# A change to a kernel

A Trainium2 kernel in Tile. Each change is traced through the code before it is run; then its result is given, and at the end why.

## The inputs

From the reference program:

~~~python
D_MODEL = 1024
BATCH = 1
SEQ = 256
DEPTH = 2
N_EVEN = (DEPTH + 1) // 2
N_ODD = DEPTH // 2
EPS = 1e-6
CONF_WIDTH = D_MODEL // 2
CONF_KERNEL = 31
LRU_WIDTH = D_MODEL // 2
LRU_HEADS = 8
LRU_HEAD_DIM = LRU_WIDTH // LRU_HEADS
LRU_CONV = 4
LRU_C = 8.0
AB_IN = 2 * CONF_WIDTH + 2 * LRU_WIDTH
AB_OUT = CONF_WIDTH + LRU_WIDTH
ML_HEADS = 8
ML_V_DIM = D_MODEL
ML_HEAD_V = ML_V_DIM // ML_HEADS
ML_HEAD_QK = ML_HEAD_V // 2
ML_QK_DIM = ML_HEADS * ML_HEAD_QK
ML_CHUNK = 64
ML_IN = 2 * ML_QK_DIM + 2 * ML_V_DIM + 2 * ML_HEADS
D_FF = int(math.ceil(8 * D_MODEL / 3 / 256)) * 256
GRID_W = 64
CTX_LEN = 256
N_Q_HEADS = 8
N_KV_HEADS = 2
GQA_GROUP = N_Q_HEADS // N_KV_HEADS
HEAD_DIM = 64
WINDOW = 128
ATT_BLOCK = 128
ROPE_BASE = 10000.0
Q_DIM = N_Q_HEADS * HEAD_DIM
KV_DIM = N_KV_HEADS * HEAD_DIM
SG_GROUPS = 8
SG_HEAD = 64
SG_WIDTH = SG_GROUPS * SG_HEAD
SG_CHUNK = 128
EVEN_IN = Q_DIM + 2 * KV_DIM + 2 * SG_WIDTH
EVEN_MIX = Q_DIM + SG_WIDTH
CONV_WIDTH = D_MODEL
def setup_inputs(seed=0):
    out = dict(first_inputs(seed))
    for name, value in second_inputs(seed + 1).items():
        if name != "x":
            out[name + "_2"] = value
    return out
def setup_inputs(seed=0):
    import zlib
    import numpy as np
    out = dict(_drawn_inputs(seed))
    spreads = {}
    factors = {'lru_b_a': 8.0,
     'lru_b_x': 8.0,
     'ctx_2': 6.314,
     'c_ctx_2': 2.826,
     'b_ada_2': 2.928,
     'g_norm2_2': 3.016,
     'attn_sink_2': 8.0,
     'g_sgu_2': 6.092,
     'b_spatial_2': 6.629,
     'b_router_group_2': 8.0,
     'b_router_expert_2': 8.0}
    for name, (base, spread) in spreads.items():
        noise = np.random.default_rng([zlib.crc32(name.encode()), seed]).standard_normal(out[name].shape)
        drawn = base * np.exp(spread * noise) if base else spread * noise
        out[name] = __import__('jax').numpy.asarray(drawn.astype(out[name].dtype))
    for name, factor in factors.items():
        out[name] = (out[name] * factor).astype(out[name].dtype)
    return out
~~~

## The kernel

This version passes the check below. Parts that the changes do not touch are left out, as marked.

~~~python
from contextlib import ExitStack, contextmanager
import numpy as np
import concourse.bass as bass
import concourse.tile as tile
from concourse import mybir
from concourse._compat import with_exitstack
from concourse.bass import ds
F32 = mybir.dt.float32
F32R = mybir.dt.float32r
U32 = mybir.dt.uint32
AF = mybir.ActivationFunctionType
ALU = mybir.AluOpType
AX = mybir.AxisListType
PSUM = bass.MemoryType.PSUM
S = 256
D = 1024
DFF = 2816
EPS = 1e-6
NEXP = 32
# ... lines 20 to 26 stand in the diff
LAST = 3
def chunks(w):
    f = w.shape[1]
    a = w.reshape(8, 128, f // 128, 128).transpose(2, 1, 0, 3)
    return [a[i].reshape(128, 1024) for i in range(f // 128)]
def krows(w):
    return [w[i * 128:(i + 1) * 128] for i in range(w.shape[0] // 128)]
def halves(w):
    r = []
    for h in range(2):
        for i in range(0, w.shape[0], 256):
            a = w[i:i + 256, 512 * h:512 * h + 512]
            r.append(a.reshape(2, 128, 512).transpose(1, 0, 2).reshape(128, 1024))
    return r
# ... lines 41 to 52 left out
for _name, _w in [
    ("ident", 128), ("mlmask", 256), ("ma", 128), ("mb", 128), ("rc", 256), ("rs", 256), ("perm", 128),
# ... lines 55 to 61 left out
def consts():
    f = np.float32
    c = np.zeros((128, NCST), f)
# ... lines 65 to 78 left out
    ang = np.concatenate([ar, ar, ac, ac], axis=1).T
    put("rc", np.tile(np.cos(ang.astype(np.float64)), (2, 1)))
    put("rs", np.tile(np.sin(ang.astype(np.float64)), (2, 1)))
    p = np.zeros((128, 128), f)
# ... lines 83 to 91 left out
def host_layout(inp):
# ... lines 93 to 95 left out
    st = []
    w = g["ab_w_in"][0]
    ch = chunks(w)
    st += [ch[j] for p in range(4) for j in (4 + p, p)]
    st += [ch[j] for p in range(4) for j in (12 + p, 8 + p)]
    kr = krows(g["ab_w_out"][0])
    st += kr[4:] + kr[:4]
    def ffn(l):
        a, b, c = chunks(g["ffn_w_gate"][l]), chunks(g["ffn_w_up"][l]), krows(g["ffn_w_down"][l])
        r = []
        for i in range(0, 22, 2):
            r += a[i:i + 2] + b[i:i + 2]
            if i:
                r += c[i - 2:i]
# ... lines 110 to 122 stand in the diff
    w = chunks(g["w_in_odd_2"][0])
    st += [w[j] for p in range(8) for j in (8 + p, 16 + p, p)]
# ... lines 125 to 132 stand in the diff
    def put(name, v):
        o, w = PCOLS[name]
        pc[:, o:o + w] = v
    def col(v):
        return np.asarray(v).reshape(-1, 128).T
    put("g_mix", col(g["pre_mix_g"]))
    put("g_ffn", col(g["pre_ffn_g"]))
    put("ab_b", col(g["ab_b_in"]))
    put("cconv_b", col(g["conf_conv_b"]))
# ... lines 142 to 147 left out
    put("lconv_w", g["lru_conv_w"][0].reshape(4, 4, 128).transpose(2, 1, 0).reshape(128, 16))
    put("cconv_w", g["conf_conv_w"][0].reshape(31, 4, 128).transpose(2, 1, 0).reshape(128, 124))
    put("ml_qkb", col(g["ml_b_in"][0, :1024]))
    gb = np.zeros((128, 1), f)
    gb[0:8, 0] = g["ml_b_in"][0, 3072:3080]
    gb[32:40, 0] = g["ml_b_in"][0, 3080:3088]
    put("ml_gb", gb)
    put("g_n1", col(g["g_norm1_2"]))
    put("g_n2", col(g["g_norm2_2"]))
    put("oconv_w", g["conv_w_2"][0].reshape(3, 8, 128).transpose(2, 1, 0).reshape(128, 24))
    put("bada", col(g["b_ada_2"]))
    put("bsp", g["b_spatial_2"][0].T)
    rb = np.zeros((128, 2), f)
# ... lines 161 to 166 left out
    br = np.zeros((11, 1024), f)
# ... lines 168 to 172 left out
    br[7] = g["g_final_2"]
    br[9], br[10] = g["c_2"][0], g["c_ctx_2"]
    br[8, :512] = g["g_sgu_2"][0]
    out["brow"] = br
    def bd(w):
        r = np.zeros((128, 4, 128), f)
        for h in range(8):
            o = 64 * (h % 2)
# ... lines 181 to 191 stand in the diff
    out["cst"] = consts()
    out["x"] = np.ascontiguousarray(g["x"][0])
    out["ctxt"] = np.ascontiguousarray(g["ctx_2"][0])
    out["wg"] = np.ascontiguousarray(g["w_gate_2"])
    out["wu"] = np.ascontiguousarray(g["w_up_2"])
    out["wd"] = np.ascontiguousarray(g["w_down_2"])
    return out
class K:
    def __init__(self, ctx, tc, A, out):
        self.ctx, self.tc, self.A, self.out = ctx, tc, A, out
        nc = self.nc = tc.nc
        self.const = ctx.enter_context(tc.tile_pool(name="const", bufs=1))
        self.sm = ctx.enter_context(tc.tile_pool(name="sm", bufs=4))
        self.brp = ctx.enter_context(tc.tile_pool(name="brp", bufs=2))
        self.wk = ctx.enter_context(tc.tile_pool(name="wk", bufs=2))
        self.taps = {}
        c = self.const
        self.x = c.tile([128, 2, D], F32, name="x")
        for t in range(2):
            nc.sync.dma_start(self.x[:, t], A["x"][128 * t:128 * t + 128])
        self.pc = c.tile([128, NPC], F32, name="pc")
        nc.scalar.dma_start(self.pc, A["pcol"])
        self.cst = c.tile([128, NCST], F32, name="cst")
        nc.scalar.dma_start(self.cst, A["cst"])
# ... lines 216 to 218 left out
        self.n_w = 0
# ... lines 220 to 223 left out
    def splitting(self):
        with self.tc.tile_pool(name="sp", bufs=SPB) as self.sp:
            yield
    @contextmanager
    def banks(self, **n):
        with ExitStack() as es:
            for name, k in n.items():
                setattr(self, name, es.enter_context(self.tc.tile_pool(name=name, bufs=k, space=PSUM)))
            yield
# ... lines 233 to 238 left out
    def slot(self):
# ... lines 240 to 242 left out
        for pool, b in self.rings:
            if i < b:
                return pool.tile([128, WT], F32, name="w")
# ... lines 246 to 252 left out
    def brow(self, name, n=D):
        t = self.brp.tile([128, D], F32, name="brow")
        i = BROW[name]
        self.nc.scalar.dma_start(t[:, :n], self.A["brow"][i:i + 1, :n].to_broadcast([128, n]))
        return t
    def next_w(self):
        i = self.n_w
        self.n_w += 1
        if i % 2 == 0:
            self.cur_w = self.slot()
            self.nc.sync.dma_start(self.cur_w, self.A["wst"][i // 2])
        return self.split(self.cur_w[:, (i % 2) * 1024:(i % 2) * 1024 + 1024])
    def split(self, w):
        n = w.shape[-1]
        hi = self.sp.tile([128, n], F32R, name="hi")
        lo = self.sp.tile([128, n], F32R, name="lo")
        self.nc.scalar.activation(hi, w, AF.Copy)
        self.nc.vector.tensor_sub(lo, w, hi.bitcast(F32))
        return hi, lo
    def split_to(self, hi, lo, v, eng=None):
        if eng == "v":
            self.nc.vector.tensor_copy(hi, v)
        else:
            self.nc.scalar.activation(hi, v, AF.Copy)
        self.nc.vector.tensor_sub(lo, v, hi.bitcast(F32))
    def mm(self, *a, **k):
        self.nc.tensor.matmul(*a, **k)
    def bank(self):
        return self.ps.tile([128, 512], F32, name="ps")
    def ws(self, xT, w=None, bank=None):
        hi, lo = w or self.next_w()
        hi = hi.rearrange("p (k f) -> p k f", k=8)
        lo = lo.rearrange("p (k f) -> p k f", k=8)
        o = (bank or self.bank)()[:, :S]
        xh, xl = xT
        for k in range(8):
            self.mm(o, hi[:, k], xh[:, k], start=(k == 0), stop=False)
            self.mm(o, hi[:, k], xl[:, k], start=False, stop=False)
            self.mm(o, lo[:, k], xh[:, k], start=False, stop=(k == 7))
        return o
    def acc4(self):
        return [[self.pa.tile([128, 512], F32, name="pa") for _ in range(2)] for _ in range(2)]
    def ts(self, acc, yh, yl, first, last):
        hi, lo = self.next_w()
# ... lines 297 to 301 left out
    def acc2(self):
        return [self.pa.tile([128, 512], F32, name="pa") for _ in range(2)]
    def half(self, xT):
        acc = self.acc2()
        for kp in range(4):
            hi, lo = self.next_w()
# ... lines 308 to 316 left out
    def ts_last(self, acc, ys, finish, first=False):
        ws = [self.next_w() for _ in ys]
# ... lines 319 to 327 left out
    def rstd(self, ss, n, w=1):
        nc = self.nc
        ms = self.sm.tile([128, 16], F32, name="ms")
        nc.vector.tensor_scalar(ms[:, :w], ss, 1.0 / n, EPS, op0=ALU.mult, op1=ALU.add)
        rs = self.sm.tile([128, 16], F32, name="rs")
        nc.gpsimd.tensor_tensor(rs[:, :w], ms[:, :w], self.mhalf[:, :w], op=ALU.pow)
        return rs[:, :w]
    def sumsq(self, v):
        j = self.wk.tile([128, D], mybir.dt.bfloat16, name="junk1", bufs=1)
        ss = self.sm.tile([128, 2], F32, name="ss")
        self.nc.scalar.activation(j[:, :v.shape[-1]], v, AF.Square, accum_out=ss[:, 0:1])
        return ss[:, 0:1]
    def meansq(self, hs, ss=None):
        if ss is None:
            ss = self.sm.tile([128, 2], F32, name="ss")
# ... lines 343 to 348 left out
    def rstd2(self, ss):
# ... lines 350 to 352 left out
        rs = self.sm.tile([128, 1], F32, name="rs2")
# ... lines 354 to 357 left out
    def norm_T(self, x, gcol, shcol=None, pool=None, xn=None, banks=None, ss=None):
        nc = self.nc
        hi = pool.tile([128, 8, S], F32R, name="xTh")
        lo = pool.tile([128, 8, S], F32R, name="xTl")
        if xn is None:
            xn = self.wk.tile([128, 2, D], F32, name="xn", bufs=1)
        banks = banks or [self.bank() for _ in range(4)]
        for t in range(2):
            rs = self.rstd2(ss[t] if ss else self.meansq(self.xhalf(x, t)))
            nc.vector.tensor_scalar(xn[:, t], x[:, t], rs, None, op0=ALU.mult)
            for k in range(8):
                o = 256 * (k % 2) + 128 * t
                nc.tensor.transpose(banks[k // 2][:, o:o + 128], xn[:, t, k * 128:k * 128 + 128], self.ident)
        for k in range(8):
            p = banks[k // 2][:, 256 * (k % 2):256 * (k % 2) + 256]
            if shcol is None:
                nc.scalar.activation(hi[:, k], p, AF.Copy, scale=gcol(k))
                nc.vector.scalar_tensor_tensor(lo[:, k], p, gcol(k), hi[:, k].bitcast(F32),
                                               op0=ALU.mult, op1=ALU.subtract)
            else:
                v = self.wk.tile([128, S], F32, name="hm")
                nc.scalar.activation(v, p, AF.Identity, scale=gcol(k), bias=shcol(k))
                self.split_to(hi[:, k], lo[:, k], v, "v")
        return hi, lo
    def post(self, acc, g):
        nc = self.nc
        self.xss = [None, None]
        def finish(t):
            ss = self.meansq(acc[t])
# ... lines 387 to 389 left out
            rs = self.rstd2(ss)
            self.add_x(t, tmp, rs)
        return finish
    def add_x(self, t, tmp, rs=None):
        nc = self.nc
        ss = self.sm.tile([128, 2], F32, name="xss")
# ... lines 396 to 407 left out
def phase_ab(self):
    nc, tc = self.nc, self.tc
    with ExitStack() as es:
        es.enter_context(self.banks(ps=4, pa=4))
        p = es.enter_context(tc.tile_pool(name="ab", bufs=1))
        w2 = es.enter_context(tc.tile_pool(name="ab2", bufs=2))
# ... lines 414 to 429 left out
        xT = self.norm_T(self.x, lambda k: self.pcol("g_mix", k), pool=p)
        y = p.tile([128, 4, S + 32], F32, name="yconf")
        nc.vector.memset(y[:, :, 0:32], 0.0)
        for c in range(4):
            pg = self.ws(xT)
# ... lines 435 to 441 left out
        for c in range(4):
            pr = self.ws(xT)
            nc.scalar.activation(rec[:, c, 4:], pr, AF.Identity, bias=self.pcol("ab_b", 12 + c))
            pg = self.ws(xT)
# ... lines 446 to 456 left out
                ps = self.ps.tile([128, 512], F32, name="ps")
# ... lines 458 to 483 left out
        for c in range(4 - PECONV, 4):
            ps = self.bank()
            for k in range(31):
# ... lines 487 to 489 left out
                self.mm(ps[:, :S], dg, y[:, c, 2 + k:2 + k + S], start=(k == 0), stop=(k == 30))
            nc.scalar.activation(z[:, c], ps[:, :S], AF.Identity, bias=self.pcol("cconv_b", c))
        ob = ones.to_broadcast([128, 128])
        ps = self.ps.tile([128, 512], F32, name="ps")
        for c in range(4):
            self.mm(ps[:, :S], ob, z[:, c], start=(c == 0), stop=(c == 3))
# ... lines 496 to 498 left out
        sq = y[:, :, 32:]
        nc.scalar.activation(sq, z, AF.Square)
        ps = self.ps.tile([128, 512], F32, name="ps")
        for c in range(4):
            self.mm(ps[:, :S], ob, sq[:, c], start=(c == 0), stop=(c == 3))
        vr = w2.tile([128, S], F32, name="vr", bufs=1)
        nc.vector.tensor_scalar(vr, ps[:, :S], EPS, None, op0=ALU.add)
        sd = w2.tile([128, S], F32, name="sd", bufs=1)
        nc.scalar.activation(sd, vr, AF.Sqrt)
        nc.vector.reciprocal(sd, sd)
        nc.vector.tensor_mul(mu, sd, sd)
        nc.vector.scalar_tensor_tensor(mu, vr, -0.5, mu, op0=ALU.mult, op1=ALU.mult)
        nc.vector.scalar_tensor_tensor(sd, mu, 1.5, sd, op0=ALU.add, op1=ALU.mult)
        nc.vector.tensor_mul(z, z, sd[:, None, :].to_broadcast([128, 4, S]))
        for c in range(4):
            nc.scalar.activation(z[:, c], z[:, c], AF.Silu, scale=self.pcol("cln_g", c), bias=self.pcol("cln_b", c))
            self.split_to(yh[:, c], yl[:, c], z[:, c])
# ... lines 516 to 521 left out
def log1p(self, out, z, tmp):
    nc = self.nc
    s, q = tmp
    nc.vector.tensor_scalar(q, z, 2.0, None, op0=ALU.add)
    nc.vector.reciprocal(q, q)
    nc.vector.tensor_mul(s, z, q)
    nc.vector.tensor_mul(q, s, s)
    nc.vector.tensor_scalar(out, q, 2.0 / 17, 2.0 / 15, op0=ALU.mult, op1=ALU.add)
    for c in (13, 11, 9, 7, 5, 3, 1):
        nc.vector.tensor_mul(out, out, q)
        nc.vector.tensor_scalar(out, out, 2.0 / c, None, op0=ALU.add)
# ... lines 533 to 535 left out
def phase_ffn(self, l, tiles):
    nc, tc = self.nc, self.tc
    with ExitStack() as es:
        es.enter_context(self.banks(ps=4, pa=4))
        p = es.enter_context(tc.tile_pool(name="ffn", bufs=1))
        w2 = es.enter_context(tc.tile_pool(name="ffn2", bufs=3))
        gpost = self.brow(f"post_ffn{l}")
        self.ada(es.enter_context(tc.tile_pool(name="adap", bufs=1)), tiles)
        xT = self.norm_T(self.x, lambda k: self.pcol("g_ffn", 8 * l + k), pool=p, ss=self.xss)
        acc = self.acc4()
        NC = DFF // 128
        def gate_up(c):
            g, u = self.ws2(xT, 2), None
            u = self.ws2(xT, 2)
            r = []
            for i in range(2):
# ... lines 552 to 557 left out
                self.split_to(yh, yl, y)
                r.append((yh, yl))
# ... lines 560 to 569 left out
        for i in range(4 - LAST):
            self.ts(acc, *before[1][i], False, False) if i < 2 else None
        ys = (before[1] + prev[1])[4 - LAST:]
        self.ts_last(acc, ys, self.post(acc, gpost))
    self.tap(f"ffn{l}", self.x.rearrange("p t d -> p (t d)"))
def ws2(self, xT, n):
    return [self.ws(xT) for _ in range(n)]
K.phase_ffn = phase_ffn
K.ws2 = ws2
# ... lines 579 to 596 stand in the diff
        nc.scalar.activation(ig, pg[0:8], AF.Identity, bias=self.pc[0:8, o_:o_ + 1])
# ... lines 598 to 604 stand in the diff
        o2, _ = PCOLS["ml_qkb"]
        for c in range(4):
            ps = self.ws(xT)
            for j in range(2):
                r = slice(64 * j, 64 * j + 64)
                nc.scalar.activation(kz[r, 2 * c + j], ps[r], AF.Identity, bias=self.pc[r, o2 + 4 + c:o2 + 5 + c])
# ... lines 611 to 617 stand in the diff
        nc.vector.tensor_tensor_scan(B, one.to_broadcast([8, S]), lf, 0.0, op0=ALU.mult, op1=ALU.add)
        g = gb[0:8]
        nc.vector.tensor_sub(g, ig, B)
# ... lines 621 to 627 stand in the diff
        for t in range(2):
            nc.tensor.transpose(ps[:, 64 * t:64 * t + 64], gb[:, 128 * t:128 * t + 128], self.ident[0:64, 0:64])
        nc.vector.tensor_copy(gn, ps[:, :128].rearrange("p (t c) -> p t c", t=2))
        en = p.tile([128, 2, 8], F32, name="en")
        nc.scalar.activation(en, gn[:, :, 32:40], AF.Exp, scale=-1.0)
        v = p.tile([128, 2, 8, 129], F32, name="v")
        nc.vector.memset(v[:, :, :, 128:129], 1.0)
        for hf in range(2):
            acc = self.half(xT)
            for t in range(2):
                nc.vector.tensor_add(v[:, t, 4 * hf:4 * hf + 4, 0:128],
# ... lines 639 to 644 stand in the diff
            self.mm(pq[:, 0:256], kz[:, h, 0:128], q[:, h // 2], start=True, stop=True)
            self.mm(pq[:, 256:384], kz[:, h, 128:256], q[:, h // 2, 128:256], start=True, stop=True)
            pm = self.bank()
            self.mm(pm[:, :S], self.ident[:, h:h + 1].to_broadcast([128, 128]), nM, start=True, stop=True)
            e = w2.tile([128, 384], F32, name="e")
            nc.vector.scalar_tensor_tensor(e[:, 0:256], pm[:, 0:256], gn[:, 0, h:h + 1], mask,
                                           op0=ALU.add, op1=ALU.min)
            nc.vector.scalar_tensor_tensor(e[:, 256:384], pm[:, 128:256], gn[:, 1, h:h + 1], mask[:, 0:128],
# ... lines 653 to 679 stand in the diff
        for hf in range(2):
            acc = self.half(xT)
# ... lines 682 to 689 stand in the diff
            ps = self.bank()
            for t in range(2):
                g = go[:, t, 128 * h:128 * h + 128]
                nc.vector.scalar_tensor_tensor(g, nd[:, t, h, 0:128], f[:, t, h:h + 1], g, op0=ALU.mult, op1=ALU.mult)
                nc.tensor.transpose(ps[:, 128 * t:128 * t + 128], g, self.ident)
            nc.scalar.activation(yh[:, h], ps[:, :S], AF.Copy)
            nc.vector.tensor_sub(yl[:, h], ps[:, :S], yh[:, h].bitcast(F32))
# ... lines 697 to 702 stand in the diff
    for k in range(yh.shape[1]):
        ps = self.ps.tile([128, 512], F32, name="ps")
        for t in range(2):
            nc.tensor.transpose(ps[:, t * 128:t * 128 + 128], v[:, t, k * 128:k * 128 + 128], self.ident)
        nc.scalar.activation(yh[:, k], ps[:, :S], AF.Copy)
        nc.vector.tensor_sub(yl[:, k], ps[:, :S], yh[:, k].bitcast(F32))
K.phase_ml = phase_ml
K.nat_T = nat_T
SEC = {"sh1": 0, "sc1": 1, "g1": 2, "sh2": 3, "sc2": 4, "g2": 5}
def ada_setup(self):
    c = self.const
    self.adac = c.tile([128, 2, 48], F32, name="adac")
    self.adax = c.tile([128, 16], F32, name="adax")
def ada(self, p, tiles):
    nc = self.nc
    cb = p.tile([128, 2, D], F32, name="cb")
    for j, n in ((0, "c"), (1, "cctx")):
        i = BROW[n]
        nc.scalar.dma_start(cb[:, j], self.A["brow"][i:i + 1].to_broadcast([128, D]))
    nc.scalar.activation(cb, cb, AF.Silu)
    o = PCOLS["bada"][0]
    with self.background():
        for i in tiles:
            w = p.tile([128, 2, D], F32, name="wa", bufs=3)
            nc.sync.dma_start(w, self.A["wada"][i].rearrange("p (a k) -> p a k", a=2))
            l, i = divmod(2 * i, 48)
            junk = p.tile([128, D], mybir.dt.bfloat16, name="aj")
            for j, d in ((0, self.adac[:, l]), (1, self.adax)):
                if j == 0 or (l == 0 and i < 16):
                    for a in range(2):
                        nc.vector.scalar_tensor_tensor(junk, w[:, a], 1.0, cb[:, j], op0=ALU.mult, op1=ALU.mult,
                                                       accum_out=d[:, i + a:i + a + 1])
                    nc.vector.tensor_add(d[:, i:i + 2], d[:, i:i + 2], self.pc[:, o + 48 * l + i:o + 48 * l + i + 2])
def adacol(self, l, name):
    o = 8 * SEC[name]
    return self.adac[:, l, o:o + 8]
def gain(self, gname, l, sc):
    o, _ = PCOLS[gname]
    G = self.sm.tile([128, 8], F32, name="G", bufs=2)
    self.nc.vector.scalar_tensor_tensor(G, sc, 1.0, self.pc[:, o + 8 * l:o + 8 * l + 8], op0=ALU.add, op1=ALU.mult)
    return G
def bcast_cols(self, col, dst):
    for h in range(2):
        ps = self.ps.tile([128, 512], F32, name="ps")
        for k in range(4):
            j = 4 * h + k
# ... lines 749 to 757 stand in the diff
    else:
        t = ps
# ... lines 760 to 769 stand in the diff
def ctx_setup(self, pool):
    nc = self.nc
# ... lines 772 to 794 stand in the diff
        po = outer.enter_context(tc.tile_pool(name="evo", bufs=1))
        yh = po.tile([128, 8, S], F32R, name="yh")
        yl = po.tile([128, 8, S], F32R, name="yl")
        with ExitStack() as es:
            es.enter_context(self.banks(ps=4, tp=1, pv=1, pa=2))
            p = es.enter_context(tc.tile_pool(name="ev", bufs=1))
            w2 = es.enter_context(tc.tile_pool(name="ev2", bufs=2))
            self.even_body(p, w2, yh, yl)
        tail()
        with self.banks(ps=4, pa=4):
            g1 = self.brp.tile([128, D], F32, name="brow")
            self.bcast_cols(self.adacol(0, "g1"), g1)
# ... lines 807 to 810 left out
            self.ts_last(acc, [(yh[:, k], yl[:, k]) for k in order[8 - LAST:]], self.gated_add(acc, g1))
    self.tap("mix0", self.x.rearrange("p t d -> p (t d)"))
def even_body(self, p, w2, yh, yl):
    nc = self.nc
    wsp = p.tile([128, 8, 128], F32, name="wsp")
    nc.scalar.dma_start(wsp, self.A["wsp"].rearrange("p (h i) -> p h i", h=8))
    gsgu = self.brow("g_sgu", 512)
    nsink = p.tile([128, 8], F32, name="nsink")
    o, _ = PCOLS["sink"]
    nc.vector.tensor_scalar(nsink, self.pc[:, o:o + 8], -1.0, None, op0=ALU.mult)
# ... lines 821 to 827 stand in the diff
    for t in range(2):
        mc, mk = (slice(384, 512), self.cs("ma")) if t == 0 else (slice(256, 384), self.cs("mb"))
        for c in range(4):
            self.attend(qr[:, c, 128 * t:128 * t + 128], c, mc, mk, nsink, w2,
                        yh[:, c, 128 * t:128 * t + 128], yl[:, c, 128 * t:128 * t + 128])
    ug = p.tile([128, 2, 512], F32, name="ug")
    z = p.tile([128, 2, 512], F32, name="z")
    acc = self.half(xT)
    for t in range(2):
        s = self.sm.tile([128, 4], F32, name="sgs")
        nc.scalar.activation(z[:, t], acc[t], AF.Gelu, accum_out=s[:, 0:1])
        nc.vector.tensor_scalar(s[:, 1:2], s[:, 0:1], 1.0 / 512, None, op0=ALU.mult)
        nc.vector.tensor_scalar(z[:, t], z[:, t], s[:, 1:2], None, op0=ALU.subtract)
        rs = self.rstd(self.sumsq(z[:, t]), 512)
        nc.vector.scalar_tensor_tensor(z[:, t], z[:, t], rs, gsgu[:, :512], op0=ALU.mult, op1=ALU.mult)
    acc = self.half(xT)
# ... lines 844 to 846 left out
    for hh in range(2):
        ps = self.bank()
        for i in range(4):
            h = 4 * hh + i
            self.mm(ps[:, 128 * i:128 * i + 128], wsp[:, h], z[:, :, 64 * h:64 * h + 64], start=True, stop=True)
        for i in range(4):
            h = 4 * hh + i
            u = ug[:, :, 64 * h:64 * h + 64]
            nc.vector.scalar_tensor_tensor(u, ps[:, 128 * i:128 * i + 128].rearrange("p (t c) -> p t c", t=2),
                                           self.pc[:, o + h:o + h + 1], u, op0=ALU.add, op1=ALU.mult)
    self.nat_T(ug, yh[:, 4:8], yl[:, 4:8])
def attend(self, q, c, mc, mk, nsink, w2, oh, ol):
    nc = self.nc
    st = self.sm.tile([128, 6, 2], F32, name="ast")
    P = w2.tile([128, 2, 512], F32, name="P")
    ns = nsink[:, c:8:4]
    for g in range(2):
        ps = self.bank()
        self.mm(ps, q, self.kc[:, g], start=True, stop=False)
        self.mm(ps[:, mc], self.ident, mk, start=False, stop=True)
        nc.vector.tensor_reduce(st[:, 0, g:g + 1], ps, axis=AX.X, op=ALU.max, negate=True)
        nc.vector.tensor_scalar(st[:, 1, g:g + 1], st[:, 0, g:g + 1], 0.125, ns[:, g:g + 1],
                                op0=ALU.mult, op1=ALU.min)
        nc.scalar.activation(P[:, g], ps, AF.Exp, scale=0.125, bias=st[:, 1, g:g + 1],
                             accum_out=st[:, 2, g:g + 1])
    nc.vector.tensor_sub(st[:, 3], st[:, 1], ns)
    nc.scalar.activation(st[:, 3], st[:, 3], AF.Exp)
    nc.vector.tensor_add(st[:, 4], st[:, 2], st[:, 3])
    nc.vector.reciprocal(st[:, 5], st[:, 4])
    for g in range(2):
        nc.vector.tensor_scalar(P[:, g], P[:, g], st[:, 5, g:g + 1], None, op0=ALU.mult)
    PT = w2.tile([128, 2, 4, 128], F32, name="PT")
    for g in range(2):
        pt = self.tp.tile([128, 512], F32, name="tp")
        for kb in range(4):
            nc.tensor.transpose(pt[:, 128 * kb:128 * kb + 128], P[:, g, 128 * kb:128 * kb + 128], self.ident)
        if g:
            nc.vector.tensor_copy(PT[:, g], pt.rearrange("p (k q) -> p k q", k=4))
        else:
            nc.scalar.activation(PT[:, g], pt.rearrange("p (k q) -> p k q", k=4), AF.Copy)
    po = self.pv.tile([128, 512], F32, name="pv")
    for kb in range(4):
        for g in range(2):
            r = slice(64 * g, 64 * g + 64)
            self.mm(po[r, 0:128], self.vc[:, kb, r], PT[:, g, kb], start=(kb == 0), stop=(kb == 3),
                    tile_position=(0, 64 * g))
    nc.scalar.activation(oh, po[:, 0:128], AF.Copy)
    nc.vector.tensor_sub(ol, po[:, 0:128], oh.bitcast(F32))
def gated_add(self, acc, g):
    nc = self.nc
    self.xss = [None, None]
    def finish(t):
        tmp = self.wk.tile([128, 2, 512], F32, name="ptmp")
# ... lines 900 to 903 left out
def rope(self, ps, out, pool):
    nc = self.nc
    t = pool.tile([128, S], F32, name="rt")
    nc.scalar.activation(t, ps, AF.Copy)
    pp = self.ps.tile([128, 512], F32, name="ps")
    self.mm(pp[:, :S], self.cs("perm"), t, start=True, stop=True)
    u = pool.tile([128, S], F32, name="ru")
    nc.vector.tensor_mul(u, pp[:, :S], self.cs("rs"))
    nc.vector.tensor_mul(out, t, self.cs("rc"))
    nc.vector.tensor_add(out, out, u)
def phase_odd(self):
    nc, tc = self.nc, self.tc
    with ExitStack() as es:
        es.enter_context(self.banks(ps=4, pa=4))
        p = es.enter_context(tc.tile_pool(name="od", bufs=1))
        w2 = es.enter_context(tc.tile_pool(name="od2", bufs=2))
        G1 = self.gain("g_n1", 1, self.adacol(1, "sc1"))
        sh = self.adacol(1, "sh1")
        xT = self.norm_T(self.x, lambda k: G1[:, k:k + 1], lambda k: sh[:, k:k + 1], pool=p)
# ... lines 923 to 927 left out
        for c in range(8):
            cg = self.ws(xT)
            t = w2.tile([128, S], F32, name="cg")
            nc.scalar.activation(t, cg, AF.Copy)
            xt = self.ws(xT)
# ... lines 933 to 935 left out
            for k in (1, 2):
                nc.vector.scalar_tensor_tensor(v, y[:, c, k:k + S], self.pcol("oconv_w", 3 * c + k), v,
                                               op0=ALU.mult, op1=ALU.add)
            bg = self.ws(xT)
            nc.vector.tensor_mul(v, bg, v)
            self.split_to(yh[:, c], yl[:, c], v)
        g1 = self.brp.tile([128, D], F32, name="brow")
        self.bcast_cols(self.adacol(1, "g1"), g1)
        acc = self.acc4()
        for k in range(8 - LAST):
# ... lines 946 to 952 stand in the diff
    nc = self.nc
    G2 = self.gain("g_n2", l, self.adacol(l, "sc2"))
    sh = self.adacol(l, "sh2")
    wr = p.tile([128, 8, 36], F32, name="wr")
    nc.scalar.dma_start(wr, self.A["wr"][l].rearrange("p (k e) -> p k e", k=8))
    xn = p.tile([128, 2, D], F32, name="XT", bufs=2)
    xh = p.tile([128, 2, D], F32R, name="xnh")
    xl = p.tile([128, 2, D], F32R, name="xnl")
    h2 = p.tile([128, 8, S], F32, name="XT", bufs=2)
    for t in range(2):
        rs = self.rstd2(self.xss[t])
        nc.vector.tensor_scalar(xn[:, t], self.x[:, t], rs, None, op0=ALU.mult)
    for k in range(8):
        ps = self.ps.tile([128, 512], F32, name="ps")
        for t in range(2):
            nc.tensor.transpose(ps[:, t * 128:t * 128 + 128], xn[:, t, k * 128:k * 128 + 128], self.ident)
        nc.scalar.activation(h2[:, k], ps[:, :S], AF.Identity, scale=G2[:, k:k + 1], bias=sh[:, k:k + 1])
    pl = self.ps.tile([128, 512], F32, name="ps")
    for k in range(8):
        self.mm(pl[0:36, :S], wr[:, k], h2[:, k], start=(k == 0), stop=(k == 7))
    for t in range(2):
        self.split_to(xh[:, t], xl[:, t], xn[:, t])
# ... lines 975 to 977 left out
    pt = self.ps.tile([128, 512], F32, name="ps")
    for t in range(2):
        nc.tensor.transpose(pt[:, 64 * t:64 * t + 36], lt[:, 128 * t:128 * t + 128], self.ident[0:36, 0:36])
    L = p.tile([128, 2, 36], F32, name="L")
    nc.vector.tensor_copy(L, pt[:, :128].rearrange("p (t e) -> p t e", t=2)[:, :, 0:36])
    gl, el = L[:, :, 0:4], L[:, :, 4:36]
    iota = self.cs("iota")
    sm = p.tile([128, 16, 2], F32, name="rsm")
# ... lines 986 to 990 left out
    gm, gs, gi, v0, v1, d, w0, w1 = (sm[:, i] for i in range(8))
    nc.vector.tensor_reduce(gm, gl, axis=AX.X, op=ALU.max)
    nc.vector.tensor_sub(q4[:, 0], gl, b4(gm))
    nc.scalar.activation(q4[:, 1], q4[:, 0], AF.Exp)
    nc.vector.tensor_reduce(gs, q4[:, 1], axis=AX.X, op=ALU.add)
    nc.vector.tensor_scalar(q4[:, 2], q4[:, 0], 0.0, -64.0, op0=ALU.is_equal, op1=ALU.mult)
    nc.vector.tensor_tensor(q4[:, 2], q4[:, 2], iota[:, None, 0:4].to_broadcast([128, 2, 4]), op=ALU.add)
    nc.vector.tensor_reduce(gi, q4[:, 2], axis=AX.X, op=ALU.min)
    nc.vector.tensor_tensor(q4[:, 3], q4[:, 2], b4(gi), op=ALU.is_equal)
    nc.vector.tensor_scalar(q4[:, 3], q4[:, 3], 1e30, -1e30, op0=ALU.mult, op1=ALU.add)
# ... lines 1001 to 1012 left out
    nc.vector.tensor_scalar(w0, d, 1.0, None, op0=ALU.add)
    nc.vector.tensor_mul(w0, w0, gs)
    nc.vector.reciprocal(w0, w0)
    nc.vector.tensor_mul(w1, w0, d)
    A = p.tile([128, 2, 32], F32, name="As")
# ... lines 1018 to 1020 left out
    nc.vector.tensor_tensor(A, i32, b32(tf[:, :, 0]), op=ALU.is_equal)
    nc.vector.tensor_tensor(A1, i32, b32(tf[:, :, 1]), op=ALU.is_equal)
    nc.vector.tensor_mul(W, A, b32(w0))
    nc.vector.tensor_add(A, A, A1)
# ... lines 1025 to 1030 left out
    pp = [self.ps.tile([128, 512], F32, name="ps") for _ in range(2)]
    self.mm(pp[0][:, 0:32], tri, A[:, 0], start=True, stop=True)
    self.mm(pp[1][:, 0:32], one.to_broadcast([128, 128]), A[:, 0], start=True, stop=False)
    self.mm(pp[1][:, 0:32], tri, A[:, 1], start=False, stop=True)
    for t in range(2):
        nc.vector.scalar_tensor_tensor(pos[:, t], pp[t][:, 0:32], 1.0, A[:, t], op0=ALU.add, op1=ALU.mult)
    nc.vector.tensor_scalar(pos, pos, -1.0, None, op0=ALU.add)
    mx = w2.tile([128, 1], F32, name="mx")
    nc.vector.tensor_reduce(mx, pos, axis=AX.XY, op=ALU.max)
    pm = self.ps.tile([128, 512], F32, name="ps")
    nc.tensor.transpose(pm[0:1, 0:128], mx, self.ident)
    m1 = w2.tile([1, 1], F32, name="m1")
    nc.vector.tensor_reduce(m1, pm[0:1, 0:128], axis=AX.X, op=ALU.max)
# ... lines 1044 to 1046 left out
def overflow(self, l, p, w2, g2, h2, pos, W, fl):
    nc, tc = self.nc, self.tc
    flag = nc.values_load(fl, min_val=0, max_val=1, skip_runtime_bounds_check_because="a comparison's result")
    with tc.If(flag):
# ... lines 1051 to 1056 left out
        with tc.For_i(0, NEXP, 1) as e:
            wc = w2.tile([128, 2], F32, name="wc")
# ... lines 1059 to 1062 left out
                ps = [self.ps.tile([128, 512], F32, name="ps") for _ in range(2)]
# ... lines 1064 to 1073 left out
            for t in range(2):
# ... lines 1075 to 1077 left out
                pt = self.ps.tile([128, 512], F32, name="ps")
# ... lines 1079 to 1118 left out
def phase_moe(self, l):
    nc, tc = self.nc, self.tc
    with ExitStack() as es:
        es.enter_context(self.banks(ps=4, pa=4))
        p = es.enter_context(tc.tile_pool(name="moe", bufs=1))
        w2 = es.enter_context(tc.tile_pool(name="moe2", bufs=2))
        g2 = self.brp.tile([128, D], F32, name="brow")
# ... lines 1126 to 1130 left out
        for g in range(NEXP // GE):
# ... lines 1132 to 1140 left out
            XT = p.tile([128, 8, GE * SLOT], F32, name="XT", bufs=2)
            for k in range(8):
                ps = self.ps.tile([128, 512], F32, name="ps")
                o = ps[:, :GE * SLOT]
                for t in range(2):
                    r = P[:, t].rearrange("p a b -> p (a b)")
                    self.mm(o, xh[:, t, 128 * k:128 * k + 128], r, start=(t == 0), stop=False)
                    self.mm(o, xl[:, t, 128 * k:128 * k + 128], r, start=False, stop=(t == 1))
                nc.scalar.activation(XT[:, k], o, AF.Identity, scale=G2[:, k:k + 1], bias=sh[:, k:k + 1])
            ys, pts = [], []
            for pr in range(GE // 2):
                es_ = (e0 + 2 * pr, e0 + 2 * pr + 1)
                gu = []
                for _ in range(2):
                    wt = self.expert_pair(l)
                    ps = self.ps.tile([128, 512], F32, name="ps")
                    for k in range(8):
                        for j in range(2):
                            s0 = SLOT * (2 * pr + j)
                            self.mm(ps[64 * j:64 * j + 64], XT[:, k, s0:s0 + SLOT],
                                    wt[j][k // 4][:, 512 * (k % 4):512 * (k % 4) + 512],
                                    start=(k == 0), stop=(k == 7), tile_position=(0, 64 * j))
                    gu.append(ps)
# ... lines 1164 to 1166 left out
                pt = self.ps.tile([128, 512], F32, name="ps")
                for k in range(4):
                    nc.tensor.transpose(pt[:, 128 * k:128 * k + 128], hid[:, 128 * k:128 * k + 128], self.ident)
                hT = w2.tile([128, 4, 128], F32, name="hT")
                nc.scalar.activation(hT, pt.rearrange("p (k s) -> p k s", k=4), AF.Copy)
                wt = self.expert_pair(l)
                py = [self.pa.tile([128, 512], F32, name="pa") for _ in range(2)]
                for k in range(4):
                    for h in range(2):
                        for j in range(2):
                            o = 1024 * (k % 2) + 512 * h
                            self.mm(py[h][64 * j:64 * j + 64], hT[:, k, 64 * j:64 * j + 64],
                                    wt[j][k // 2][:, o:o + 512],
                                    start=(k == 0), stop=(k == 3), tile_position=(0, 64 * j))
                y = w2.tile([128, D], F32, name="y")
                nc.vector.tensor_copy(y[:, 0:512], py[0])
                nc.scalar.activation(y[:, 512:], py[1], AF.Copy)
                ys.append(y)
                pt = self.ps.tile([128, 512], F32, name="ps")
                for t in range(2):
                    nc.tensor.transpose(pt[:, 128 * t:128 * t + 128],
                                        Pw[:, t, 2 * pr:2 * pr + 2].rearrange("p a b -> p (a b)"), self.ident)
                PT = w2.tile([128, 2, 128], F32, name="PTm")
                nc.scalar.activation(PT, pt[:, :S].rearrange("p (t s) -> p t s", t=2), AF.Copy)
                pts.append(PT)
            for t in range(2):
                for h in range(2):
                    c = slice(512 * h, 512 * h + 512)
                    po = self.pa.tile([128, 512], F32, name="pa")
                    for i in range(GE // 2):
                        self.mm(po, pts[i][:, t], ys[i][:, c], start=(i == 0), stop=(i == GE // 2 - 1))
                    tmp = self.wk.tile([128, 512], F32, name="ptmp")
# ... lines 1199 to 1201 left out
def final(self):
    nc = self.nc
    g = self.brow("g_final")
    for t in range(2):
        rs = self.rstd(self.sumsq(self.x[:, t]), D)
        o = self.wk.tile([128, D], F32, name="xn", bufs=1)
        nc.vector.scalar_tensor_tensor(o, self.x[:, t], rs, g, op0=ALU.mult, op1=ALU.mult)
        nc.sync.dma_start(self.out[128 * t:128 * t + 128], o)
for _f in (load_expert, prefetch, expert_pair, route, overflow, phase_moe, final):
    setattr(K, _f.__name__, _f)
@with_exitstack
def kernel_body(ctx: ExitStack, tc: tile.TileContext, A, out: bass.AP):
    k = K(ctx, tc, A, out)
    k.ada_setup()
    with ExitStack() as right:
        with k.splitting(), tc.tile_pool(name="kvp", bufs=1) as kvp, tc.tile_pool(name="ring1", bufs=R1) as ring1:
            k.rings = [(ring1, R1)]
            k.ctx_setup(kvp)
# ... lines 1220 to 1227 stand in the diff
                k.n_load = 0
                old, k.rings, k.n_ring = (k.rings, k.n_ring), k.rings2, 0
                k.prefetch(0, R2A)
                k.rings, k.n_ring = old
            k.phase_even(tail)
        k.rings2.append((right.enter_context(tc.tile_pool(name="ring2b", bufs=R2B, side="right")), R2B))
        k.rings, k.n_ring = k.rings2, R2A
        k.prefetch(0, R2B)
        k.phase_moe(0)
        with k.splitting():
            k.phase_odd()
# ... lines 1239 to 1241 left out
        with k.banks(ps=1):
            k.final()
_OUT = ((1, S, D), "float32")
def kernel(**inputs):
# ... lines 1246 to 1248 left out
    arrays, A = {}, {}
    for name, a in host_layout(inputs).items():
        arrays[f"in_{name}_dram"] = a
        A[name] = nc.dram_tensor(f"in_{name}_dram", a.shape, mybir.dt.from_np(a.dtype), kind="ExternalInput").ap()
    out = nc.dram_tensor("out_0_dram", _OUT[0], mybir.dt.from_np(np.dtype(_OUT[1])), kind="ExternalOutput").ap()
    with tile.TileContext(nc) as tc:
        kernel_body(tc, A, out[0])
    r = _run(nc, [arrays], core_ids=[0])
    return r.results[0]["out_0_dram"]
~~~

## The check

Each version is built for the chip and then run in the instruction-level simulator with its race detector on. The run must end, and the outputs must be finite and agree with the reference within bounds. A version can fail by a data race, a semaphore race, a deadlock, NaN or inf, wrong values, a read of memory that it has not written, or a refusal by the build. The simulator fills memory that was never written with NaN and refuses most reads of bytes that still belong to an earlier tile. Tile gives a tile its slot at its first write; tiles of one tag take their slots in the order in which the code first writes them, while other ready work may be reordered; a deadlock over slots is found when the kernel is built.

## Change 1, to the kernel above

~~~diff
--- before.py
+++ after.py
@@ -20,7 +20,7 @@
 SLOT = 64
 WT = 2048
 SPB = 3
-R1 = 6
+R1 = 5
 ADAB = 2
 R2A = 7
 R2B = 4
@@ -110,13 +110,19 @@
         return r + c[20:]
     st += ffn(0)
     w = g["ml_w_in"][0]
-    st += chunks(w[:, :1024]) + halves(w[:, 1024:2048]) + halves(w[:, 2048:3072])
+    mg = np.zeros((1024, 128), f)
+    mg[:, 0:8] = w[:, 3072:3080]
+    mg[:, 32:40] = w[:, 3080:3088]
+    st += chunks(mg) + chunks(w[:, :1024]) + halves(w[:, 1024:2048]) + halves(w[:, 2048:3072])
     st += krows(g["ml_w_out"][0])
+    w = g["w_in_even_2"][0]
+    kvw = chunks(w[:, 512:768])
+    st += kvw
+    st.append(np.zeros((128, 1024), f))
     st += ffn(1)
-    w = g["w_in_even_2"][0]
     q = w[:, :512].reshape(1024, 2, 4, 64).transpose(0, 2, 1, 3).reshape(1024, 512)
     zu = np.concatenate([w[:, 1280:1792], w[:, 768:1280]], axis=1)
-    st += chunks(w[:, 512:768]) + chunks(q) + halves(zu)
+    st += kvw + chunks(q) + halves(zu)
     wo = g["w_out_even_2"][0]
     att = wo[:512].reshape(2, 4, 64, 1024).transpose(1, 0, 2, 3).reshape(512, 1024)
     st += krows(wo[512:]) + krows(att)
@@ -125,8 +131,6 @@
     st += krows(g["w_out_odd_2"][0])
     st = np.stack(st).reshape(-1, 2, 128, 1024).transpose(0, 2, 1, 3).reshape(-1, 128, WT)
     out["wst"] = np.ascontiguousarray(st)
-    wc = chunks(g["w_in_even_2"][0][:, 512:768])
-    out["wctx"] = np.ascontiguousarray(np.stack(wc).transpose(1, 0, 2).reshape(128, WT))
     a = g["w_ada_2"].reshape(2, 1024, 24, 2, 128).transpose(0, 2, 4, 3, 1)
     out["wada"] = np.ascontiguousarray(a).reshape(48, 128, WT)
     pc = np.zeros((128, NPC), f)
@@ -181,11 +185,6 @@
             r[o:o + 64, h // 2, o:o + 64] = w[0, h]
         return r.reshape(128, 512)
     out["lrug"] = np.concatenate([bd(g["lru_w_a"]), bd(g["lru_w_x"])], axis=1)
-    mg = np.zeros((128, 8, 128), f)
-    w = g["ml_w_in"][0].reshape(8, 128, 3088).transpose(1, 0, 2)
-    mg[:, :, 0:8] = w[:, :, 3072:3080]
-    mg[:, :, 32:40] = w[:, :, 3080:3088]
-    out["mlg"] = mg.reshape(128, 1024)
     out["wsp"] = np.ascontiguousarray(g["w_spatial_2"][0].transpose(2, 0, 1)).reshape(128, 1024)
     wr = np.concatenate([g["w_router_group_2"], g["w_router_expert_2"]], axis=2)
     out["wr"] = np.ascontiguousarray(wr.reshape(2, 8, 128, 36).transpose(0, 2, 1, 3)).reshape(2, 128, 288)
@@ -579,18 +578,16 @@
 def phase_ml(self):
     nc, tc = self.nc, self.tc
     with ExitStack() as es:
-        es.enter_context(self.banks(ps=4, pa=4))
+        first = es.enter_context(ExitStack())
+        first.enter_context(self.banks(ps=6, pa=2))
         p = es.enter_context(tc.tile_pool(name="ml", bufs=1))
         w2 = es.enter_context(tc.tile_pool(name="ml2", bufs=2))
-        mlg = p.tile([128, 1024], F32, name="mlg")
-        nc.scalar.dma_start(mlg, self.A["mlg"])
-        mg = self.split(mlg)
         gpost = self.brow("post_mix1")
         vb = self.brow("ml_vb")
         xT = self.norm_T(self.x, lambda k: self.pcol("g_mix", 8 + k), pool=p, ss=self.xss)
         one = p.tile([8, 1], F32, name="one")
         nc.vector.memset(one, 1.0)
-        pg = self.ws(xT, mg)
+        pg = self.ws(xT)
         gt = p.tile([8, 5, S], F32, name="gt")
         ig, f, l1, z, q_ = (gt[:, i] for i in range(5))
         o_, _ = PCOLS["ml_gb"]
@@ -598,7 +595,7 @@
         nc.scalar.activation(f, pg[32:40], AF.Identity, bias=self.pc[32:40, o_:o_ + 1])
         q = p.tile([128, 4, S], F32, name="q")
         kz = p.tile([128, 8, S], F32, name="kz")
-        nc.vector.memset(kz, 0.0)
+        nc.gpsimd.memset(kz, 0.0)
         for c in range(4):
             ps = self.ws(xT)
             nc.scalar.activation(q[:, c], ps, AF.Identity, bias=self.pcol("ml_qkb", c))
@@ -611,7 +608,7 @@
         nc.vector.scalar_tensor_tensor(z, f, -1.0, f, op0=ALU.mult, op1=ALU.max)
         nc.scalar.activation(z, z, AF.Exp, scale=-1.0)
         gb = p.tile([64, S], F32, name="gb")
-        nc.vector.memset(gb, 0.0)
+        nc.gpsimd.memset(gb, 0.0)
         self.log1p(l1, z, [gb[0:8], q_])
         lf, B, M = z, q_, l1
         nc.vector.scalar_tensor_tensor(lf, f, 0.0, l1, op0=ALU.min, op1=ALU.subtract)
@@ -621,7 +618,7 @@
         nc.vector.tensor_tensor_scan(M, g, g, 0.0, op0=ALU.max, op1=ALU.max)
         nc.vector.tensor_add(gb[32:40], B, M)
         nM = p.tile([128, S], F32, name="nM")
-        nc.vector.memset(nM, 0.0)
+        nc.gpsimd.memset(nM, 0.0)
         nc.vector.tensor_scalar(nM[0:8], M, -1.0, None, op0=ALU.mult)
         gn = p.tile([128, 2, 64], F32, name="gn")
         ps = self.ps.tile([128, 512], F32, name="ps")
@@ -639,6 +636,8 @@
                                      acc[t].rearrange("p (a b) -> p a b", a=4),
                                      vb[:, 512 * hf:512 * hf + 512].rearrange("p (a b) -> p a b", a=4))
         nd = p.tile([128, 2, 8, 129], F32, name="nd")
+        ss = p.tile([128, 2, 8], F32, name="hss")
+        f = p.tile([128, 2, 8], F32, name="f")
         mask = self.cs("mlmask")
         for h in range(8):
             pq = self.bank()
@@ -653,27 +652,25 @@
                                            op0=ALU.add, op1=ALU.min)
             nc.scalar.activation(e, e, AF.Exp)
             nc.vector.scalar_tensor_tensor(e, pq[:, 0:384], 0.125, e, op0=ALU.mult, op1=ALU.mult)
-            n0 = self.ps.tile([128, 512], F32, name="ps")
-            self.mm(n0[:, 0:129], e[:, 0:128], v[:, 0, h], start=True, stop=True)
-            n1 = self.ps.tile([128, 512], F32, name="ps")
-            self.mm(n1[:, 0:129], e[:, 128:256], v[:, 0, h], start=True, stop=False)
-            self.mm(n1[:, 0:129], e[:, 256:384], v[:, 1, h], start=False, stop=True)
-            nc.scalar.activation(nd[:, 0, h], n0[:, 0:129], AF.Copy)
-            nc.scalar.activation(nd[:, 1, h], n1[:, 0:129], AF.Copy)
-        f = p.tile([128, 2, 8], F32, name="f")
-        for t in range(2):
-            sm = self.sm.tile([128, 4, 8], F32, name="mls", bufs=2)
-            sq = w2.tile([128, 8, 128], F32, name="sq", bufs=1)
-            den = nd[:, t, :, 128]
-            nc.vector.scalar_tensor_tensor(sm[:, 0], den, -1.0, den, op0=ALU.mult, op1=ALU.max)
-            nc.vector.tensor_max(sm[:, 0], sm[:, 0], en[:, t])
-            nc.vector.reciprocal(sm[:, 1], sm[:, 0])
-            nc.scalar.activation(sq, nd[:, t, :, 0:128], AF.Square)
-            nc.vector.tensor_reduce(sm[:, 2], sq, axis=AX.X, op=ALU.add)
-            nc.vector.tensor_mul(sm[:, 3], sm[:, 1], sm[:, 1])
-            nc.vector.tensor_mul(sm[:, 2], sm[:, 2], sm[:, 3])
-            rs = self.rstd(sm[:, 2], 128, 8)
-            nc.vector.tensor_mul(f[:, t], rs, sm[:, 1])
+            pn = self.bank()
+            self.mm(pn[:, 0:129], e[:, 0:128], v[:, 0, h], start=True, stop=True)
+            self.mm(pn[:, 129:258], e[:, 128:256], v[:, 0, h], start=True, stop=False)
+            self.mm(pn[:, 129:258], e[:, 256:384], v[:, 1, h], start=False, stop=True)
+            nc.scalar.activation(nd[:, :, h], pn[:, 0:258].rearrange("p (t d) -> p t d", t=2), AF.Copy)
+            for t in range(2):
+                j = w2.tile([128, 128], mybir.dt.bfloat16, name="hj")
+                nc.scalar.activation(j, nd[:, t, h, 0:128], AF.Square, accum_out=ss[:, t, h:h + 1])
+            if h % 4 == 3:
+                c = slice(h - 3, h + 1)
+                sm = self.sm.tile([128, 4, 2, 4], F32, name="mls", bufs=2)
+                den = nd[:, :, c, 128]
+                nc.vector.scalar_tensor_tensor(sm[:, 0], den, -1.0, den, op0=ALU.mult, op1=ALU.max)
+                nc.vector.tensor_max(sm[:, 0], sm[:, 0], en[:, :, c])
+                nc.vector.reciprocal(sm[:, 1], sm[:, 0])
+                nc.vector.tensor_mul(sm[:, 3], sm[:, 1], sm[:, 1])
+                nc.vector.tensor_mul(sm[:, 2], ss[:, :, c], sm[:, 3])
+                rs = self.rstd(sm[:, 2].rearrange("p t h -> p (t h)"), 128, 8).rearrange("p (t h) -> p t h", t=2)
+                nc.vector.scalar_tensor_tensor(f[:, :, c], rs, 0.5, sm[:, 1], op0=ALU.mult, op1=ALU.mult)
         ob = self.brow("ml_ob")
         hg = self.brow("head_g")
         go = kz.rearrange("p (t a) s -> p t (a s)", t=2)
@@ -682,8 +679,11 @@
             c = slice(512 * hf, 512 * hf + 512)
             for t in range(2):
                 nc.vector.tensor_add(go[:, t, c], acc[t], ob[:, c])
-                nc.scalar.activation(go[:, t, c], go[:, t, c], AF.Sigmoid)
-                nc.vector.tensor_mul(go[:, t, c], go[:, t, c], hg[:, c])
+                nc.scalar.activation(go[:, t, c], go[:, t, c], AF.Tanh, scale=0.5)
+                nc.vector.scalar_tensor_tensor(go[:, t, c], go[:, t, c], 1.0, hg[:, c], op0=ALU.add, op1=ALU.mult)
+        cT = self.ctx_norm(p)
+        first.close()
+        es.enter_context(self.banks(ps=4, pa=4))
         yh, yl = xT
         acc = self.acc4()
         for h in range(8):
@@ -697,6 +697,8 @@
             if h < 8 - LAST:
                 self.ts(acc, yh[:, h], yl[:, h], h == 0, False)
         self.ts_last(acc, [(yh[:, h], yl[:, h]) for h in range(8 - LAST, 8)], self.post(acc, gpost))
+        self.kv(cT, 0, False, w2)
+        self.n_w += 1
     self.tap("x3", self.x.rearrange("p t d -> p (t d)"))
 def nat_T(self, v, yh, yl):
     nc = self.nc
@@ -749,9 +751,9 @@
             self.mm(ps[:, 128 * k:128 * k + 128], col[:, j:j + 1].to_broadcast([128, 128]), self.ident,
                     start=True, stop=True)
         self.nc.scalar.activation(dst[:, 512 * h:512 * h + 512], ps, AF.Copy)
-def kv(self, xT, w, off, rope, w2, bank=None):
+def kv(self, xT, off, rope, w2):
     nc, kc, vc = self.nc, self.kc, self.vc
-    ps = self.ws(xT, w(0), bank)
+    ps = self.ws(xT)
     if rope:
         t = w2.tile([128, S], F32, name="kt")
         self.rope(ps, t, w2)
@@ -760,10 +762,10 @@
     for g in range(2):
         r = slice(64 * g, 64 * g + 64)
         nc.scalar.activation(kc[r, g, off:off + S], t[r], AF.Copy)
-    ps = self.ws(xT, w(1), bank)
+    ps = self.ws(xT)
     t = w2.tile([128, S], F32, name="vt")
     nc.scalar.activation(t, ps, AF.Copy)
-    pt = (bank or self.bank)()
+    pt = self.bank()
     for i in range(2):
         nc.tensor.transpose(pt[:, 128 * i:128 * i + 128], t[:, 128 * i:128 * i + 128], self.ident)
     nc.vector.tensor_copy(vc[:, off // 128:off // 128 + 2], pt[:, :S].rearrange("p (a b) -> p a b", a=2))
@@ -772,23 +774,14 @@
     self.kc = pool.tile([128, 2, 2 * S], F32, name="kc")
     self.vc = pool.tile([128, 4, 128], F32, name="vc")
     nc.vector.memset(self.kc, 0.0)
-def phase_ctx(self, cp):
+def ctx_norm(self, cp):
     nc = self.nc
-    cx = cp.tile([128, 2, D], F32, name="cx")
+    cx = self.wk.tile([128, 2, D], F32, name="xn", bufs=1)
     nc.scalar.dma_start(cx, self.A["ctxt"].rearrange("(t p) d -> p t d", p=128))
-    wctx = cp.tile([128, WT], F32, name="wctx")
-    nc.scalar.dma_start(wctx, self.A["wctx"])
     G = cp.tile([128, 8], F32, name="Gc")
     o, _ = PCOLS["g_n1"]
     nc.vector.scalar_tensor_tensor(G, self.adax[:, 8:16], 1.0, self.pc[:, o:o + 8], op0=ALU.add, op1=ALU.mult)
-    cT = self.norm_T(cx, lambda k: G[:, k:k + 1], lambda k: self.adax[:, k:k + 1], pool=cp, xn=cx)
-    def w(j):
-        v = wctx[:, 1024 * j:1024 * j + 1024]
-        hi = cp.tile([128, 1024], F32R, name="chi")
-        lo = cp.tile([128, 1024], F32R, name="clo")
-        self.split_to(hi, lo, v)
-        return hi, lo
-    self.kv(cT, w, 0, False, cp)
+    return self.norm_T(cx, lambda k: G[:, k:k + 1], lambda k: self.adax[:, k:k + 1], pool=cp, xn=cx)
 def phase_even(self, tail):
     nc, tc = self.nc, self.tc
     with ExitStack() as outer:
@@ -821,7 +814,7 @@
     G1 = self.gain("g_n1", 0, self.adacol(0, "sc1"))
     sh = self.adacol(0, "sh1")
     xT = self.norm_T(self.x, lambda k: G1[:, k:k + 1], lambda k: sh[:, k:k + 1], pool=p, ss=self.xss)
-    self.kv(xT, lambda j: None, S, True, w2)
+    self.kv(xT, S, True, w2)
     qr = p.tile([128, 4, S], F32, name="qr")
     for c in range(4):
         self.rope(self.ws(xT), qr[:, c], w2)
@@ -946,7 +939,7 @@
             self.ts(acc, yh[:, k], yl[:, k], k == 0, False)
         self.ts_last(acc, [(yh[:, k], yl[:, k]) for k in range(8 - LAST, 8)], self.gated_add(acc, g1))
     self.tap("mix1", self.x.rearrange("p t d -> p (t d)"))
-for _f in (ada_setup, ada, adacol, gain, bcast_cols, kv, ctx_setup, phase_ctx, phase_even, even_body, attend, gated_add, rope, phase_odd):
+for _f in (ada_setup, ada, adacol, gain, bcast_cols, kv, ctx_setup, ctx_norm, phase_even, even_body, attend, gated_add, rope, phase_odd):
     setattr(K, _f.__name__, _f)
 I32 = mybir.dt.int32
 def route(self, l, p, w2):
@@ -1220,8 +1213,6 @@
             k.phase_ab()
             k.phase_ffn(0, range(0, 20))
             k.phase_ml()
-            with tc.tile_pool(name="cx", bufs=1) as cp, k.banks(ps=3):
-                k.phase_ctx(cp)
             k.phase_ffn(1, range(20, 48))
             def tail():
                 k.rings2 = [(right.enter_context(tc.tile_pool(name="ring2a", bufs=R2A, side="right")), R2A)]
~~~

### Trace

1. The diff in order.
   - R1 goes from 6 to 5, one fewer 8 KiB slot in ring1.
   - The stream `wst` gains `chunks(mg)` before the ml weights, and `kvw` plus a zero block before `ffn(1)`. `wctx` and `mlg` leave the inputs.
   - `phase_ml` opens `banks(ps=6, pa=2)` under a nested stack `first`, takes its gate weights from the stream, and moves three memsets to gpsimd.
   - `hss` and `f` are allocated before the head loop. The two numerator banks merge into one, `pn`, and the statistics are formed per four heads.
   - Sigmoid becomes Tanh, with a factor 0.5 in `f`.
   - `ctx_norm(p)` runs before `first.close()`, then `banks(ps=4, pa=4)` opens. `self.kv(cT, ...)` and `self.n_w += 1` end the phase.
   - `kv` loses `w` and `bank`. `phase_ctx` becomes `ctx_norm`, with `cx` under the wk tag "xn" and its outputs in the caller's pool. The separate cx phase goes.

2. Does the stream stay aligned with its reads?
   - ab is 8 + 8 + 8 = 24 blocks and ffn(0) is 66, so ml starts at 90, an even index.
   - ml takes 1 + 8 + 8 + 8 + 8 = 33 (90..122), kvw takes 123 and 124, and the zero block is 125.
   - `next_w` loads at even indices: 124 loads pair (124, 125), and `self.n_w += 1` skips 125. ffn(1) starts at 126, which is even.
   - The even phase then reads 2 + 4 + 8 + 8 = 22 and ends at 214. The odd phase reads 24 + 8 and ends at 246, so `reshape(-1, 2, ...)` divides.
   - Reads in `phase_ml` follow the same order: gate, 8 qk, 8 v, 8 o, 8 out, 2 kv. This is aligned.

3. Is the gate matmul the same? `mg` places the columns at 0:8 and 32:40, and `chunks` produces the [p, k, f] layout that `ws` unpacks. The reads `pg[0:8]` and `pg[32:40]` match.

4. Do two groups in `pn` disturb each other?
   - Columns 0:129 are one finished matmul. The second start, on 129:258, clears the has_written bits of the bank but not its data, as the Trainium skill's PSUM page states.
   - The third matmul then adds on 129:258, where the second set the bits. The first group adds nothing further.
   - The width is 258 * 4 = 1032 bytes, inside one 2 KiB bank. The values stand.

5. Are the statistics right?
   - At h = 3, c = 0:4; at h = 7, c = 4:8. `den` is [128, 2, 4], matching `sm[:, 0]` and `en[:, :, c]`.
   - `ss[:, t, h:h+1]` is written by the Square of each head before h % 4 == 3 reads it. `rstd` receives 8 columns and returns 8, rearranged to (2, 4).
   - Sigmoid(x) = 0.5 * (1 + tanh(x/2)). The gate stores (1 + tanh) * hg and `f` carries the 0.5. These agree.
   - The old gate `f` had its last read in `lf`, before the name is rebound.

6. Are the gpsimd memsets legal? `kz`, `gb` and `nM` are SBUF tiles, and the later writes into each are ordered behind the memset by the dependency tracking. No PSUM operand is involved.

7. Is there an SBUF space problem? The phase drops `mlg` (4 KiB) and `sq` (4 KiB), and ring1 drops 8 KiB. It adds two 256-byte `hj` slots and small tiles. Growth is not positive, so no sum is needed.

8. Does `adax` hold its values when `ctx_norm` reads it? `ada` with tiles 0..19 runs in `phase_ffn(0, ...)`, and writes `adax` for doubled indices below 16, that is tiles 0..7. All 16 columns are written.

9. Which slots does `cT` take?
   - `norm_T` allocates `hi = pool.tile([128, 8, S], F32R, name="xTh")` and `lo` as "xTl". The phase's first call had `pool=p`, and `ctx_norm(p)` passes the same `p`.
   - `p` is `tile_pool(name="ml", bufs=1)`, and neither tile overrides `bufs`. Each tag therefore has one slot, held by `xT` since its first write.
   - When is `xT` dead? After the second `half(xT)` comes `cT = self.ctx_norm(p)`, and only then `yh, yl = xT`.
   - The output loop writes `yh[:, h]` and `yl[:, h]` for h = 0..7. `ts` and `ts_last` read them through h = 7, so the last accessors of the old tiles lie after the first write of the new ones.
   - In the old code the context used pool `cx` after the phase had closed, so this overlap is new.

10. Could reordering let the output projection finish first, so that `cT` takes the slot afterwards?
   - The output projection needs no `cT` data, so the SBUF tags alone leave that order conceivable. PSUM decides it.
   - `ctx_norm` calls `norm_T` without `banks`, so it takes 4 banks from the old six-bank `ps`. Their transposes write all four, and only `nc.scalar.activation(hm, p, ...)` followed by `split_to(hi[:, k], ...)` uses them up.
   - The first `hi[:, 0]` write needs the "xTh" slot. It waits for the release of the old `xT` tile, hence for `ts_last`.
   - `hm` comes from wk with 2 buffers. k = 0 and k = 1 fill both, each held until its split is done, so k = 2 cannot evacuate. Banks 2..3 of the four `norm_T` banks stay held, with `hm` stuck.

11. Can the output projection run with those banks held?
   - `first.close()` ends the 6 + 2 pools, and 4 + 4 pools cover the same eight banks. `acc4` needs all four `pa` banks through to `ts_last`, and each head also needs a `ps` bank.
   - If a held bank lies under the new `pa`, some accumulator never starts and `ts_last` cannot complete. If the held banks lie only under the new `ps`, two `ps` banks could remain, so PSUM may not close the loop by itself. This corrects the weight put on PSUM in step 10.
   - The pool change itself closes it where the new pools wait for the old pools' tiles: those tiles wait for `hi`, `hi` waits for `xT`, and `xT` waits for `yh` in the new banks.
   - The program order says the same. The new "xTh" tile is written before `yh[:, 0]`, on a one-slot tag whose holder is still to be accessed. The wait is circular on the printed order.

12. Could the overlap instead show as stale or overwritten data? A release depends on all accessors of a tile, so the slot is not handed over early. The symptom is a wait, not a wrong read.

13. Weighing. The stream parity, the shared bank and the gate algebra all close. The single-slot tags "xTh" and "xTl", reallocated while `yh, yl = xT` still lies ahead, leave `cT` waiting for tiles whose last use sits behind it across the PSUM pool change. The expected result is a slot deadlock found at the build, before any value is computed.

Verdict before the run: it deadlocks (chance of passing: 5 in 100).

### Result

The version deadlocked.

~~~text
DeadlockException: Deadlock detected!
Tile xTh_4180 (needed by I-4224, InstTensorCopy from kernel.py::273) is waiting for a slot of tag 'xTh' (without tag= or offset=, a tile's tag is its name) of pool 'ml' (bufs=1); all of that tag's slots are held by xTh_3318.
Tile hm_4230 (needed by I-4231, InstActivation from kernel.py::378) is waiting for a slot of tag 'hm' (without tag= or offset=, a tile's tag is its name) of pool 'wk' (bufs=2); all of that tag's slots are held by hm_4222, hm_4226.
Tile hi_4346 (needed by I-4348, InstActivation from kernel.py::268) is waiting for a slot of tag 'hi' (without tag= or offset=, a tile's tag is its name) of pool 'sp' (bufs=3); all of that tag's slots are held by hi_4273, hi_4298, hi_4321.
Tile w_4870 (needed by I-4871, InstDMACopy from kernel.py::262) is waiting for a slot of tag 'w' (without tag= or offset=, a tile's tag is its name) of pool 'ring1' (bufs=5); all of that tag's slots are held by w_4344, w_4406, w_4416, w_4527, w_4810.
Tile brow_6748 (needed by I-6749, InstDMACopy from kernel.py::255) is waiting for a slot of tag 'brow' (without tag= or offset=, a tile's tag is its name) of pool 'brp' (bufs=2); all of that tag's slots are held by brow_3314, brow_4580.
If the tiles on a line above must be live at the same time, raise bufs= for their tag or give some of them another tag.
  line 1245, in kernel: with tile.TileContext(nc) as tc:
~~~

## Trying a fix

Step 9 found it: xTh_4180 is the context tile, and xTh_3318, the phase's `xT`, holds the one slot of tag 'xTh' in pool ml. The repair must place the tag's second use after `ts_last`; moving the call adds no SBUF, where separate tags would add 16 KiB.

~~~diff
--- before.py
+++ after.py
@@ -682,5 +682,4 @@
                 nc.scalar.activation(go[:, t, c], go[:, t, c], AF.Tanh, scale=0.5)
                 nc.vector.scalar_tensor_tensor(go[:, t, c], go[:, t, c], 1.0, hg[:, c], op0=ALU.add, op1=ALU.mult)
-        cT = self.ctx_norm(p)
         first.close()
         es.enter_context(self.banks(ps=4, pa=4))
@@ -698,4 +697,5 @@
                 self.ts(acc, yh[:, h], yl[:, h], h == 0, False)
         self.ts_last(acc, [(yh[:, h], yl[:, h]) for h in range(8 - LAST, 8)], self.post(acc, gpost))
+        cT = self.ctx_norm(p)
         self.kv(cT, 0, False, w2)
         self.n_w += 1
~~~

All accesses to the old pair now precede the second xTh and xTl writes, and the context transposes take the four new ps banks after every head has used its own. The stream order is unchanged. Trace step 7 omitted `vt`, 2 KiB in two slots, but the phase still shrinks by about 13 KiB. The remaining risk is a numerical or left-out-line fault that the deadlock hid. Chance of passing: 88 in 100.

The patched version passed the check.

The run confirms that calling `ctx_norm` after `ts_last` removes the slot deadlock and that the stream order and values hold; the patched version was not run on a chip. It cures the fault. The move was not the only repair open: tags or slots of its own for the context's pair would also end the wait for the slot. The move gives up one overlap: the context's "xTh" and "xTl" writes now wait for the output projection's last reads, though the `ctxt` load may go ahead. The forecast's SBUF total was not measured separately. The printed lines show no second place to mend.

## Why change 1 failed

The rule that decides the case, from the code and the message: a tag of a `bufs=1` pool has one slot, unless its tiles set `bufs` themselves, and the next tile of that tag gets it only after the last access of the tile before. The wait becomes a deadlock when those accesses are themselves held up behind the waiting tile. `norm_T` names its outputs itself, so a second call on the same pool asks for the same slots. Before the change, `phase_ctx` passed its own pool "cx", opened after `phase_ml` had closed, so each pool met `norm_T` once.

On a chip. The build stops while the instructions are being ordered, so no program exists and nothing reaches a chip.

The trace in hindsight. The verdict before the run was right, and step 9 decided it. Step 10 found the `hm` stall as well.

Step 10 is false in "Banks 2..3 of the four `norm_T` banks stay held": `banks[k // 2]` with k = 2 first to stall leaves indices 1, 2 and 3, three banks. Step 11 carries the slip on in "two `ps` banks could remain": with three held under a four-bank pool, one remains.

Step 11's closing of the loop through the pool change rests on a guess about how the new pools wait for the old. The deadlock shows that the loop closes, not by which bank. The step's last sentence, "The wait is circular on the printed order", claims too much: other ready work may be reordered, so the order of the code alone would let the output projection finish first, and something else must hold it up. The patch moves the context's slot use and its bank use together, so its run does not tell the two apart. In the patched version the context takes its banks from the new `ps`, after the heads.

Step 7 leaves out the "vt" tile, 1 KiB in each of two slots of `w2`; its conclusion that SBUF use does not grow stands. The stream count of step 2, 246 blocks in all, recounts correctly.

To carry over. When a helper that allocates by fixed tile names is called a second time on a `bufs=1` pool, check that the last access of the first tiles comes before the first write of the second, or that it can run while the second waits. Banks and other slots that the waiting work holds can prevent that, above all where PSUM pools are swapped in between. Otherwise give the second call slots of its own.
